# A change to a kernel

A Trainium2 kernel in Tile. Each change is traced through the code before it is run; then its result is given, and at the end why.

## The inputs

From the reference program:

~~~python
D_MODEL = 1024
BATCH = 1
SEQ = 512
DEPTH = 2
N_A_LAYERS = DEPTH // 2
N_B_LAYERS = DEPTH - N_A_LAYERS
A_HEADS = 16
A_HEAD_DIM = D_MODEL // A_HEADS
A_QKV_WIDTH = 3 * A_HEADS * A_HEAD_DIM
Q_BLOCK = 128
B_GROUPS = ((128, 1), (512, 4), (2048, 16))
B_N_GROUPS = len(B_GROUPS)
B_HEADS_PER_GROUP = 8
B_HEAD_DIM = 64
B_WINDOW_STEPS = 128
B_Q_WIDTH = B_N_GROUPS * B_HEADS_PER_GROUP * B_HEAD_DIM
B_OUT_WIDTH = B_HEADS_PER_GROUP * B_HEAD_DIM
B_KV_WIDTH = 2 * B_Q_WIDTH
ALIBI_TOTAL_HEADS = B_N_GROUPS * B_HEADS_PER_GROUP
D_FF = 2816
CONV_WIDTH = 3
RMS_EPS = 1e-6
CHUNK = 64
N_EVEN = (DEPTH + 1) // 2
N_ODD = DEPTH // 2
EPS = 1e-6
ROPE_THETA = 10000.0
GM_GROUPS = 4
GM_GROUP_DIM = 128
GM_WIDTH = GM_GROUPS * GM_GROUP_DIM
GM_BLOCK = 128
MLA_HEADS = 8
MLA_Q_RANK = 384
MLA_KV_RANK = 256
MLA_NOPE = 64
MLA_ROPE = 32
MLA_V = 64
MLA_QK = MLA_NOPE + MLA_ROPE
ATTN_BLOCK = 128
EVEN_IN = 2 * GM_WIDTH + MLA_Q_RANK + MLA_KV_RANK + MLA_ROPE
RET_HEADS = 4
def setup_inputs(seed=0):
    out = dict(first_inputs(seed))
    for name, value in second_inputs(seed + 1).items():
        if name != "x":
            out[name + "_2"] = value
    return out
def setup_inputs(seed=0):
    import zlib
    import numpy as np
    out = dict(_drawn_inputs(seed))
    spreads = {}
    factors = {'mla_q_a_norm_2': 4.993,
     'mla_kv_a_norm_2': 3.434,
     'mla_q_norm_2': 4.904,
     'mla_k_norm_2': 5.011,
     'gm_v_norm_2': 3.221,
     'gm_b_s_2': 2.843,
     'ret_out_norm_2': 3.09}
    for name, (base, spread) in spreads.items():
        noise = np.random.default_rng([zlib.crc32(name.encode()), seed]).standard_normal(out[name].shape)
        drawn = base * np.exp(spread * noise) if base else spread * noise
        out[name] = __import__('jax').numpy.asarray(drawn.astype(out[name].dtype))
    for name, factor in factors.items():
        out[name] = (out[name] * factor).astype(out[name].dtype)
    return out
~~~

## The kernel

This version passes the check below. Parts that the changes do not touch are left out, as marked.

~~~python
import math
from contextlib import ExitStack
import numpy as np
import concourse.bass as bass
import concourse.tile as tile
from concourse import mybir
F32 = mybir.dt.float32
F32R = mybir.dt.float32r
BF16 = mybir.dt.bfloat16
AF = mybir.ActivationFunctionType
ALU = mybir.AluOpType
AX = mybir.AxisListType
P = 128
T = 512
NT = T // P
D = 1024
KD = D // P
EPS = 1e-6
NEG = -1.0e30
DFF = 2816
KF = DFF // P
CHUNK = 1024
B_ORDER = [((0, 1), (0, 2)), ((1, 1), (1, 2)), ((0, 0), (1, 0))]
B_ORDER += [((2, 0), (3, 0)), ((2, 1), (2, 2)), ((3, 1), (3, 2))]
B_FILL = [5.2] * 4 + [7.8] * 4 + [5.2] * 2 + [3.5] * 6 + [2.6] * 8 + [5.2] * 4 + [2.6] * 4
class Plan:
    def __init__(self, nc, pool, raws, splits):
        self.nc, self.pool = nc, pool
        self.raws, self.splits = raws, splits
        self.order, self.at, self.loaded, self.done = [], 0, 0, 0
        self.raw, self.parts = {}, {}
    def add(self, key, ap, kt, cols, gain=None, k0=0):
        kc = max(1, CHUNK // cols)
        for k0 in range(k0, kt, kc):
            k1 = min(kt, k0 + kc)
            self.order.append(((key, k0), ap[:, k0 * cols : k1 * cols], k1 - k0, cols, gain))
    def _load(self, i):
        _, ap, kc, cols, _ = self.order[i]
        t = self.pool.tile([P, CHUNK], F32, tag="raw", name=f"raw{i}", bufs=self.raws)
        self.nc.sync.dma_start(out=t[:, : kc * cols], in_=ap)
        self.raw[i] = t
    def _split(self, i):
        (_, k0), _, kc, cols, gain = self.order[i]
        n = kc * cols
        raw = self.raw.pop(i)
        hi = self.pool.tile([P, CHUNK], F32R, tag="whi", name=f"whi{i}", bufs=self.splits)
        lo = self.pool.tile([P, CHUNK], F32R, tag="wlo", name=f"wlo{i}", bufs=self.splits)
        if gain is None:
            self.nc.scalar.copy(hi[:, :n], raw[:, :n])
            self.nc.vector.tensor_sub(lo[:, :n], raw[:, :n], hi[:, :n].bitcast(F32))
        else:
            for k in range(kc):
                c = slice(k * cols, (k + 1) * cols)
# ... lines 54 to 60 left out
    def load(self, i):
        while self.loaded < min(len(self.order), i + 1, self.done + self.raws):
            self._load(self.loaded)
            self.loaded += 1
    def ahead(self, i, splits=None):
        n = len(self.order)
        while self.done < min(n, i + (splits or self.splits)):
            self.load(self.done + self.raws)
            self._split(self.done)
            self.done += 1
        self.load(self.done + self.raws)
    def take(self, key, k0):
        i = self.at
        assert self.order[i][0] == (key, k0), (self.order[i][0], (key, k0))
        self.ahead(i)
        self.at += 1
        hi, lo, kc, cols = self.parts.pop(i)
        return [
            (hi[:, k * cols : (k + 1) * cols], lo[:, k * cols : (k + 1) * cols]) for k in range(kc)
        ]
class Kernel:
    def __init__(self, ctx, tc, a, out, stop=None):
        self.ctx, self.tc, self.nc, self.a, self.out = ctx, tc, tc.nc, a, out
        self.stop = stop
    def ps(self, tag, name):
        return self.psum.tile([P, T], F32, tag=tag, name=name, bufs=4)
    def mm3(self, out, w, x, start, stop):
        mm = self.nc.tensor.matmul
        mm(out, w[0], x[0], start=start, stop=False)
        mm(out, w[0], x[1], start=False, stop=False)
        mm(out, w[1], x[0], start=False, stop=stop)
    def split(self, hi, lo, src):
        self.nc.scalar.copy(hi, src)
        self.nc.vector.tensor_sub(lo, src, hi.bitcast(F32))
    def vec(self, name, k=0, n=1):
        if name == "fg":
            return self.fg[:, k : k + n]
        at, _ = VEC[name]
        return self.vecs[:, at + k : at + k + n]
    def proj(self, key, kt, cols, rhs, evac, hooks=None, widths=None):
        widths = widths or [P] * (cols // P)
        pss = [self.ps("pj", f"pj_{key}_{i}") for i in range(len(widths))]
        yield from self.rows(key, pss, widths, 0, kt, kt, cols, rhs, evac, hooks)
    @staticmethod
    def take_out(evac, pss, i):
        if i < len(pss) - 1:
            next(evac, None)
        else:
            for _ in evac:
                pass
# ... lines 111 to 128 left out
    def proj_tok(self, key, kt, cols, lhs, evac, hooks=None, toks=None, tag="pj"):
        pss = [self.ps(tag, f"pt_{key}_{i}") for i in range(NT)]
        toks = toks or [slice(t * P, (t + 1) * P) for t in range(NT)]
        kc = max(1, CHUNK // cols)
        out = evac(pss)
# ... lines 134 to 140 left out
                    mm = self.nc.tensor.matmul
                    o = pss[t][:, :cols]
                    mm(o, x[0], w[0], start=(k == 0), stop=False)
                    mm(o, x[0], w[1], start=False, stop=False)
                    mm(o, x[1], w[0], start=False, stop=(k == kt - 1))
                    if k == kt - 1:
                        self.take_out(out, pss, t)
                    yield 0.65 * cols / T
            if hooks and k0 in hooks:
                hooks[k0]()
    def run(self, gen, every=4):
        for n, _ in enumerate(gen):
            if n % every == every - 1:
                self.idle()
    def flush(self):
        while self.pending:
            self.idle()
    @staticmethod
    def drive(main, fill):
        gate, ended = None, False
        def step():
            nonlocal gate, ended
            gate = None
            try:
                v = next(fill)
            except StopIteration:
                ended = True
                return 0.0
            if callable(v):
                gate, v = v, 0.0
            return v
        got = 0.0
        for need in main:
            if callable(need):
                while not need():
                    assert not ended and (gate is None or gate())
                    got += step()
                continue
            got -= need
            while not ended and got < 0 and (gate is None or gate()):
                got += step()
            if ended or got < 0:
                got = 0.0
        while not ended:
            assert gate is None or gate()
            step()
    @staticmethod
    def chain(*gens):
        for g in gens:
            yield from g
    def idle(self):
        if self.pending:
            try:
                next(self.pending[0])
            except StopIteration:
                self.pending.pop(0)
    def new_norm(self, two=False):
        self.acc = self.xp.tile([P, T], F32, tag="acc", name=self.nm("acc"))
        if two:
            self.acc2 = self.xp.tile([P, T], F32, tag="rsb", name=self.nm("acc2"))
        self.xh = self.xp.tile([P, KD, T], F32R, tag="xh", name=self.nm("xh"))
        self.xl = self.xp.tile([P, KD, T], F32R, tag="xl", name=self.nm("xl"))
    def nm(self, s):
        self.n += 1
        return f"{s}_{self.n}"
    def x_ready(self, j, gain):
        if gain == "end":
            self.nc.gpsimd.dma_start(out=self.out[j * P : (j + 1) * P, :], in_=self.x[:, j, :])
            return
        self.x_parts(j, gain)
        self.x_squares(j, gain)
    def x_parts(self, j, gain):
        xj, hi, lo = self.x[:, j, :], self.xh[:, j, :], self.xl[:, j, :]
        if gain is None:
            self.split(hi, lo, xj)
            return
        g = self.vec(gain, j)
        self.nc.scalar.activation(hi, xj, AF.Copy, scale=g)
        self.nc.vector.scalar_tensor_tensor(
            out=lo, in0=xj, scalar=g, in1=hi.bitcast(F32), op0=ALU.mult, op1=ALU.subtract
        )
    def x_squares(self, j, gain):
# ... lines 223 to 225 left out
        if gain == "fg":
            sums.append((self.acc2, self.vec("fin", j)))
        for acc, scale in sums:
            if j == 0:
                nc.scalar.activation(acc, xj, AF.Square, scale=scale)
            else:
                sq = self.xp.tile([P, T], F32, tag="sq", name=self.nm("sq"))
                nc.scalar.activation(sq, xj, AF.Square, scale=scale)
                nc.vector.tensor_add(acc, acc, sq)
    def sum_cols(self, acc, name):
        ps = self.ps("ax", name)
        for t in range(NT):
            self.nc.tensor.matmul(
                ps[:, t : t + 1], acc[:, t * P : (t + 1) * P], self.ones[:, 0:1],
                start=True, stop=True,
            )
        return ps[:, :NT]
    def rsqrt(self, out, src, scale, shape):
        ms = self.sp.tile(list(shape), F32, tag="ms", name=self.nm("ms"))
        self.nc.vector.tensor_scalar(ms, src, scale, EPS, op0=ALU.mult, op1=ALU.add)
        n = math.prod(shape[1:])
        self.nc.gpsimd.tensor_tensor(out, ms, self.mhalf[:, :n], op=ALU.pow)
    def norm_cols(self):
        self.rsc = self.sp.tile([P, NT], F32, tag="rsc", name=self.nm("rsc"))
        self.rsqrt(self.rsc, self.sum_cols(self.acc, self.nm("ssc")), 1.0 / D, (P, NT))
    def spread(self, cols, out):
        ps = self.ps("ax", self.nm("spread"))
        for t in range(NT):
            self.nc.tensor.matmul(
                ps[:, t * P : (t + 1) * P], cols[:, t : t + 1].to_broadcast([P, P]), self.ident,
                start=True, stop=True,
            )
        self.nc.scalar.copy(out, ps)
    def norm_rows(self):
        self.rsb = self.xp.tile([P, T], F32, tag="rsb", name=self.nm("rsb"))
        self.spread(self.rsc, self.rsb)
    def add_to_x(self, j, ps):
        self.nc.vector.tensor_add(self.x[:, j, :], self.x[:, j, :], ps)
    def build(self):
        nc, tc, ctx, a = self.nc, self.tc, self.ctx, self.a
        self.n, self.pending = 0, []
        pool = lambda name, **k: ctx.enter_context(tc.tile_pool(name=name, bufs=1, **k))
        self.cp, self.xp = pool("const"), pool("xp")
        self.sp = ctx.enter_context(tc.tile_pool(name="small", bufs=3))
        wp = pool("w")
        self.psum = pool("psum", space=bass.MemoryType.PSUM)
        self.plan = Plan(nc, wp, 3, 3)
        cp = self.cp
        self.x = self.xp.tile([P, KD, T], F32, name="x")
        self.vecs = cp.tile([P, a["vecs"].shape[1]], F32, name="vecs")
        nc.sync.dma_start(out=self.vecs, in_=a["vecs"])
        self.ident = cp.tile([P, P], F32, name="ident")
        nc.gpsimd.dma_start(out=self.ident, in_=a["ident"])
        self.identb = cp.tile([P, P], BF16, name="identb")
        nc.vector.tensor_copy(self.identb, self.ident)
        self.ones = cp.tile([P, 1], F32, name="ones")
        nc.vector.memset(self.ones, 1.0)
        self.mhalf = cp.tile([P, 64], F32, name="mhalf")
        nc.vector.memset(self.mhalf, -0.5)
        self.fg = cp.tile([P, KD], F32, name="fg")
        nc.vector.tensor_mul(self.fg, self.vec("fin", 0, KD), self.vec("nm0", 0, KD))
        add = self.plan.add
        add("a_v0", a["a_v"][0], KD, 512)
# ... lines 289 to 293 left out
        self.plan_ffn("up0", "dn0")
        kv, mix = lambda k: self.vec("kv", k), lambda k: self.vec("mix1", k)
        add_v = lambda g: add(f"b_v{g}", a["b_v"][g], KD, 512, kv)
        def add_qk(pairs):
            name = "".join(f"{p}{g}" for p, g in pairs)
            for n, gain in (("q", mix), ("k", kv)):
                add(f"b_{n}{name}", a[f"b_{n}"][B_ORDER.index(pairs)], KD, 256, gain)
# ... lines 301 to 321 left out
        for h in range(4):
            if h > 1:
                self.plan_odd_out(h - 2)
            for n in "qk":
                add(f"o_{n}{h}", a[f"o_{n}"][h], KD, 256)
            add(f"o_v{h}", a["o_v"][h], KD, 512)
# ... lines 328 to 365 left out
    def finish(self):
        for j in range(KD):
            self.nc.sync.dma_start(out=self.out[j * P : (j + 1) * P, :], in_=self.x[:, j, :])
    def plan_out(self, name, kt, late):
        ap = self.a[name]
        for g in range(2):
            self.plan.add(f"{name}{g}", ap[g], kt - late, 256)
        for g in range(2):
            self.plan.add(f"{name}{g}", ap[g], kt, 256, k0=kt - late)
        for g in range(2, 4):
            self.plan.add(f"{name}{g}", ap[g], kt, 256)
    def out_proj(self, name, kt, late, o, gain):
        def evac(g):
            def f(pss):
                for i, ps in enumerate(pss):
                    self.add_to_x(2 * g + i, ps)
                    self.x_ready(2 * g + i, gain)
                    yield
            return f
        pss = {g: [self.ps("pj", f"{name}_{g}_{i}") for i in range(2)] for g in range(2)}
        def part(g, k0, k1):
            yield from self.rows(
                f"{name}{g}", pss[g], [P, P], k0, k1, kt, 256, lambda k, f: o(k), evac(g)
            )
        def first():
            for g in range(2):
                yield from part(g, 0, kt - late)
        def rest():
            for g in range(2):
                yield from part(g, kt - late, kt)
            for g in range(2, 4):
                yield from self.proj(f"{name}{g}", kt, 256, lambda k, f: o(k), evac(g))
        return first(), rest()
    def xrhs(self, k, f=0):
        return self.xh[:, k, :], self.xl[:, k, :]
    def attend(self, pool, name, pairs, score, value, out, step, ready, early=None, rows=None):
        nc = self.nc
        PT, Ps = {}, {}
        def scores(p, qi):
            n = (qi + 1) * P
            scs = [self.ps("ax", f"asc{name}{p}_{qi}_{h}") for h in range(2)]
            for h in range(2):
                score(p, h, qi, scs[h])
            m = self.sp.tile([P, 2], F32, tag="am", name=self.nm("am"))
            l = self.sp.tile([P, 2], F32, tag="al", name=self.nm("al"))
            scale = rows(p, qi) if rows else None
            for h in range(2):
                pt = pool.tile([P, T], F32, tag=f"ap{h}", name=f"ap{name}{p}_{qi}_{h}", bufs=2)
                c = slice(h, h + 1)
                nc.vector.tensor_reduce(m[:, c], scs[h][:, :n], axis=AX.X, op=ALU.max, negate=True)
                if rows:
                    nc.vector.tensor_mul(m[:, c], m[:, c], scale[:, c])
                nc.scalar.activation(
                    pt[:, :n], scs[h][:, :n], AF.Exp, bias=m[:, c], accum_out=l[:, c],
                    scale=scale[:, c] if rows else 1.0,
                )
                Ps[p, qi, h] = pt
            r = self.sp.tile([P, 2], F32, tag="ar", name=self.nm("ar"))
# ... lines 424 to 427 left out
        def turn(p, qi):
            if qi == 0:
                PT[p] = pool.tile([P, 20, P], F32, tag="apt", name=f"apt_{name}{p}")
# ... lines 431 to 433 left out
                tp = self.ps("ax", f"atp{name}{p}_{qi}_{h}")
# ... lines 435 to 448 left out
        def values(p):
            pv = self.ps("ax", f"apv{name}{p}")
            pt = PT.pop(p)
            for kj in range(NT):
                for h in range(2):
                    b = 16 - 4 * kj if h else 5 * kj
                    nc.tensor.matmul(
                        pv[64 * h : 64 * h + 64, kj * P :], value(p, h, kj),
                        pt[:, b : b + NT - kj, :].rearrange("p b q -> p (b q)"),
                        start=(kj == 0), stop=(kj == NT - 1),
                    )
            self.split(*out(p), pv)
# ... lines 461 to 480 left out
    def phase_a(self):
        nc, tc = self.nc, self.tc
        with ExitStack() as ctx:
            pool = ctx.enter_context(tc.tile_pool(name="pa", bufs=1))
            V = pool.tile([P, NT, D], F32, name="aV")
            oh = pool.tile([P, KD, T], F32R, name="aoh")
            ol = pool.tile([P, KD, T], F32R, name="aol")
            sel = pool.tile([P, 16], F32, name="asel")
            nc.gpsimd.dma_start(out=sel, in_=self.a["sel"])
            tri0 = pool.tile([P, P], F32, name="atri0")
            nc.gpsimd.dma_start(out=tri0, in_=self.a["tri"])
            tri = pool.tile([P, P], BF16, name="atri")
            nc.vector.tensor_copy(tri, tri0)
            ck = pool.tile([P, T], F32R, name="ack")
            nc.vector.memset(ck.bitcast(F32), 0.0)
            def evac_v(g):
                def f(pss):
                    for t in range(NT):
                        nc.scalar.activation(
                            V[:, t, g * T : (g + 1) * T], pss[t], AF.Copy, scale=self.rsc[:, t : t + 1]
                        )
                        yield
                return f
            def evac_f(pss):
                yield
                ps = pss[0][:16, :]
                t = lambda n: pool.tile([16, T], F32, tag=f"f{n}", name=f"f{n}")
# ... lines 508 to 525 left out
            KB = [pool.tile([P, T], F32R, name=f"akb{i}") for i in range(4)]
# ... lines 527 to 529 left out
            def proj_qk(p):
                def evac(pss):
                    t = [pool.tile([P, T], F32, tag=f"f{i}", name=f"aqk{p}_{i}") for i in range(2)]
# ... lines 533 to 538 left out
                    tiles = lambda h, names: [
                        pool.tile([P, T], F32R, tag=f"a{n}{h}", name=f"a{n}{p}_{h}", bufs=2)
                        for n in names
                    ]
                    def queries(h):
                        r, s = slice(64 * h, 64 * h + 64), 2 * p + h
                        qa, qb = qk[p, h] = tiles(h, ("qa", "qb"))
                        nc.gpsimd.tensor_copy(qb[high, :], sel[high, s : s + 1].to_broadcast([64, T]))
                        nc.scalar.copy(qa[low, :], t[0][r, :])
                        nc.vector.tensor_sub(qb[low, :], t[0][r, :], qa[low, :].bitcast(F32))
                        yield
                        nc.scalar.copy(qa[high, :], t[0][r, :])
                        yield
                    def keys(h):
                        r = slice(64 * h, 64 * h + 64)
                        (ka,), kb = tiles(h, ("ka",)), KB[2 * (p % 2) + h]
                        nc.scalar.copy(ka[low, :], t[1][r, :])
                        nc.vector.tensor_sub(ka[high, :], t[1][r, :], ka[low, :].bitcast(F32))
                        yield
                        nc.scalar.copy(kb[low, :], t[1][r, :])
                        qk[p, h] += ka, kb
                    started.add(p)
                    self.pending.append(self.chain(*(f(h) for h in range(2) for f in (queries, keys))))
                return self.proj(f"a_qk{p}", KD, 256, self.xrhs, evac)
            def score(p, h, qi, ps):
                qa, qb, ka, kb = qk[p, h]
                n = (qi + 1) * P
                q = slice(qi * P, n)
                nc.tensor.matmul(ps[:, :n], qa[:, q], ka[:, :n], start=True, stop=False)
                nc.tensor.matmul(ps[:, :n], qb[:, q], kb[:, :n], start=False, stop=False)
                nc.tensor.matmul(ps[:, q], self.identb, tri, start=False, stop=True)
            started, done = set(), set()
            self.run(proj_qk(0))
            self.run(self.pending.pop())
            def ready(p):
                if p not in started:
                    return False
                while (p, 1) not in qk or len(qk[p, 1]) < 4:
                    self.idle()
                return True
            def out(p):
                done.add(p)
                return oh[:, p, :], ol[:, p, :]
            begin, rest = self.out_proj("a_o", KD, 1, lambda k: (oh[:, k, :], ol[:, k, :]), "ffn0")
            def late():
                yield lambda: 6 in done
                yield from begin
# ... lines 586 to 595 left out
    def plan_ffn(self, up, dn):
        for i in range(KF):
            self.plan.add(f"{up}_{i}", self.a[up][i], KD, 256)
        self.plan_out(dn, KF, 2)
    def ffn(self, up, dn, conv, gain):
        nc, tc = self.nc, self.tc
        with ExitStack() as ctx:
            pool = ctx.enter_context(tc.tile_pool(name=f"p_{up}", bufs=1))
            mh = pool.tile([P, KF, T], F32R, name=f"mh_{up}")
            ml = pool.tile([P, KF, T], F32R, name=f"ml_{up}")
            first = {}
            def filtered(c, ps, ft):
                u = pool.tile([P, T], F32, tag="u", name=self.nm(f"u{conv}"), bufs=2)
                w = [self.vec(f"cw{conv}", tap * 2 * KF + ft) for tap in range(3)]
                nc.vector.tensor_mul(u, ps, self.rsb)
                nc.scalar.activation(c, u, AF.Identity, scale=w[2], bias=self.vec(f"cb{conv}", ft))
                for s in (1, 2):
                    nc.vector.scalar_tensor_tensor(
                        out=c[:, s:], in0=u[:, : T - s], scalar=w[2 - s], in1=c[:, s:],
                        op0=ALU.mult, op1=ALU.add,
                    )
            def evac(i):
                half, k = i % 2, i - i % 2
                gate = (half == 1) == (conv is not None)
                def f(pss):
                    c = pool.tile([P, 2, T], F32, tag=f"c{half}", name=f"c_{up}_{i}")
# ... lines 622 to 648 left out
    def phase_b(self):
        nc, tc = self.nc, self.tc
        NB = 3
        with ExitStack() as ctx:
            pool = ctx.enter_context(tc.tile_pool(name="pb", bufs=1))
            tile_ = lambda shape, dt, tag, name=None, bufs=1: pool.tile(
                list(shape), dt, tag=tag, name=name or tag, bufs=bufs
            )
            V = tile_((P, NB, NT, T), F32, "bV")
# ... lines 658 to 664 left out
            def norm_cols():
                ps = self.ps("ax", "b_ssc")
                for o in range(2):
                    for t in range(NT):
                        sl = every4[t] if o else slice(t * P, (t + 1) * P)
                        c = o * NT + t
                        nc.tensor.matmul(
                            ps[:, c : c + 1], self.acc[:, sl], self.ones[:, 0:1], start=True, stop=True
                        )
                self.rsc = self.sp.tile([P, 2 * NT], F32, tag="rsc8", name="b_rsc")
                self.rsqrt(self.rsc, ps[:, : 2 * NT], 1.0 / D, (P, 2 * NT))
            def evac_v(g):
                def f(pss):
                    for t in range(NT):
                        c = t + (NT if g else 0)
                        nc.scalar.activation(V[:, g, t, :], pss[t], AF.Copy, scale=self.rsc[:, c : c + 1])
                        yield
                return f
            qk, have = {}, set()
            def proj_v(g, hooks=None):
                toks = every4 if g else None
                yield from self.proj_tok(f"b_v{g}", KD, 512, self.xrhs, evac_v(g), hooks, toks)
                have.add(g)
# ... lines 688 to 716 left out
            def scores(u):
                p, g, h, blocks = units[u]
                Q, K = qk["q", p, g], qk["k", p, g]
                r = slice(64 * h, 64 * h + 64)
                ps = self.ps("ax", f"bs{u}")
# ... lines 722 to 761 left out
            def turn(u):
                p, g, h, blocks = units[u]
                s = live.pop(u)
                n = P * sum(len(ks) for _, ks in blocks)
                tp = self.ps("ax", f"bt{u}")
                for b in range(n // P):
                    nc.tensor.transpose(tp[:, b * P : (b + 1) * P], s[:, b * P : (b + 1) * P], self.ident)
                pt = tile_((P, T), F32, "bpt", f"bpt{u}", bufs=2)
                nc.scalar.copy(pt[:, :n], tp[:, :n])
                live[u] = pt
# ... lines 772 to 775 left out
                    pvs[p, g] = self.ps("ax", f"bpv{p}_{g}")
# ... lines 777 to 799 left out
                    ps = self.ps("ax", f"bma{p}_{g}")
# ... lines 801 to 808 left out
                ps = self.ps("ax", f"bmb{p}")
# ... lines 810 to 835 left out
                ps = self.ps("ax", f"bmc{p}")
# ... lines 837 to 845 left out
                    ps = self.ps("ax", f"bmd{p}_{g}")
# ... lines 847 to 858 left out
            def attend():
                n = len(units)
                for u in range(n + 2):
                    step = B_FILL[min(u, n - 1)] / 3
                    if u < n:
                        nxt = units[min(u + 1, n - 1)][:2]
                        yield lambda: ("k", *nxt) in qk
                        scores(u)
                    self.idle()
                    yield step
                    if 0 < u <= n:
                        turn(u - 1)
                    self.idle()
                    yield step
                    if u > 1:
                        p, g = units[u - 2][:2]
                        yield lambda: g in have
                        values(u - 2)
                        if last[p] == u - 2:
                            self.pending.append(merge(p))
                    yield step
                while self.pending:
                    self.idle()
                    yield step
            def late():
                yield lambda: 2 in merged
                yield from begin
# ... lines 886 to 888 left out
            qks = [proj_qk(pairs) for pairs in B_ORDER[1:]]
            fill = self.chain(*qks[:2], proj_v(0), *qks[2:], late())
            self.drive(attend(), fill)
            self.new_norm()
            self.run(rest)
    def phase_even(self):
        nc, tc = self.nc, self.tc
        H, QK, R = 8, 96, 32
        with ExitStack() as ctx:
            pool = ctx.enter_context(tc.tile_pool(name="pe", bufs=1))
            tile_ = lambda shape, dt, tag, name=None, bufs=1: pool.tile(
                list(shape), dt, tag=tag, name=name or tag, bufs=bufs
            )
            def load(name, shape, tag=None, bufs=1):
                t = tile_(shape, F32, tag or f"e_{name}", f"e_{name}", bufs)
                nc.gpsimd.dma_start(out=t, in_=self.a[f"e_{name}"])
                return t
# ... lines 906 to 912 left out
            nc.vector.memset(maskb[:64, 64:], NEG)
            qcol = tile_((P, 1), F32, "e_qcol")
            nc.vector.tensor_scalar(qcol, self.vec("qn"), QK**-0.5, None, op0=ALU.mult)
            rs1b = tile_((P, T), F32, "ap1", "e_rs1b", 2)
            def norm_cols():
                s1 = self.sum_cols(self.acc, "e_ss1")
                s2 = self.sum_cols(self.acc2, "e_ss2")
                t = lambda n: tile_((P, NT), F32, n)
                self.rs1, q, rs2, self.rsc = t("e_rs1"), t("e_q"), t("e_rs2"), t("e_rsc")
                self.rsqrt(self.rs1, s1, 1.0 / D, (P, NT))
                nc.vector.tensor_mul(q, self.rs1, self.rs1)
                nc.vector.tensor_mul(q, q, s2)
                self.rsqrt(rs2, q, 1.0 / D, (P, NT))
                nc.vector.tensor_mul(self.rsc, self.rs1, rs2)
# ... lines 927 to 930 left out
            def evac_c(g):
                def f(pss):
                    for i, ps in enumerate(pss):
# ... lines 934 to 940 left out
                        c = tile_((P, T), F32, "e_t", f"e_cf{n}", bufs=3)
                        nc.vector.tensor_mul(c, ps, self.rsb)
                        acc = accs[n >= 3]
                        if n in (0, 3):
                            nc.scalar.square(acc, c)
                        else:
                            sq = tile_((P, T), F32, "e_t", f"e_sq{n}", bufs=3)
                            nc.scalar.square(sq, c)
                            nc.vector.tensor_add(acc, acc, sq)
                        gain = self.vec("qa", n) if n < 3 else self.vec("kva", n - 3)
                        hi = c_all[:, 0, n, :]
                        nc.scalar.activation(hi, c, AF.Copy, scale=gain)
# ... lines 953 to 958 left out
            def norm_rows():
                self.norm_rows()
                self.spread(self.rs1, rs1b)
                def normed():
                    for j in range(KD):
                        xj = self.x[:, j, :]
                        nc.vector.scalar_tensor_tensor(
                            out=xj, in0=xj, scalar=self.vec("fin", j), in1=rs1b,
                            op0=ALU.mult, op1=ALU.mult,
                        )
                        yield
                self.pending.append(normed())
            keep = []
            held = lambda pss: keep.extend(pss) or iter(())
            self.run(self.proj("e_c0", KD, 256, self.xrhs, held, {4: norm_cols}))
            first = {0: lambda: (norm_rows(), self.run(evac_c(0)(keep)))}
            self.run(self.proj("e_c1", KD, 256, self.xrhs, evac_c(1), first))
            tabs = [
                self.xp.tile([P, NT, 4, 16], F32, tag="acc", name="e_tabq"),
# ... lines 978 to 989 left out
            def latent_cols():
                for i, n in enumerate((384, 256)):
                    self.rsqrt(rl[i], self.sum_cols(accs[i], f"e_ssl{i}"), 1.0 / n, (P, NT))
                ps = self.ps("ax", "e_kpe")
                for t in range(NT):
                    nc.tensor.transpose(
                        ps[:, t * R : (t + 1) * R], kT["pe"][:, t * P : (t + 1) * P], self.ident[:R, :R]
                    )
                nc.scalar.copy(kpe, ps[:, : NT * R].rearrange("p (t r) -> p t r", r=R))
# ... lines 999 to 1003 left out
            def evac_v(pss):
                for t, ps in enumerate(pss):
                    nc.scalar.activation(
                        v[:, t], ps.rearrange("p (g c) -> p g c", c=P), AF.Gelu_apprx_tanh,
                        scale=self.rsc[:, t : t + 1],
                    )
                    yield
            def v_sums():
                for t in range(NT):
                    sq = tile_((P, 4, P), F32, "e_t", f"e_sv{t}", bufs=3)
                    nc.vector.tensor_mul(sq, v[:, t], v[:, t])
                    nc.vector.tensor_reduce(sv[:, t], sq, axis=AX.X, op=ALU.add)
                    yield
                self.rsqrt(rv, sv, 1.0 / P, (P, NT, 4))
            def v_scaled():
                for t in range(NT):
                    nc.vector.tensor_mul(v[:, t], v[:, t], rv[:, t, :, None].to_broadcast([P, 4, P]))
                    yield
            def gating():
                for g in range(4):
                    ps = self.ps("pj", f"e_g{g}")
                    for n in range(NT):
                        nc.tensor.matmul(
                            ps[:, n * P : (n + 1) * P], v[:, n, g, :], ws[:, g, :], start=True, stop=True
                        )
                    nc.vector.scalar_tensor_tensor(
                        out=s[:, g], in0=ps.rearrange("p (n t) -> p n t", t=P), scalar=self.vec("gmv", g),
                        in1=bias[:, g : g + 1, :].to_broadcast([P, NT, P]), op0=ALU.mult, op1=ALU.add,
                    )
                    yield 0.9
            def evac_u(g):
                def f(pss):
                    for i, ps in enumerate(pss):
                        n = 2 * g + i
                        c = tile_((P, T), F32, "e_t", f"e_u{n}", bufs=3)
                        nc.vector.tensor_mul(c, ps, self.rsb)
                        self.pending.append(gated_u(n, c))
                        yield
                return f
            def gated_u(n, c):
                t = tile_((P, T), F32, "e_t", f"e_ut{n}", bufs=3)
                nc.scalar.square(t, c)
                yield
                nc.vector.tensor_scalar(t, t, 0.044715, 1.0, op0=ALU.mult, op1=ALU.add)
                nc.vector.tensor_mul(t, t, c)
                nc.scalar.activation(t, t, AF.Tanh, scale=math.sqrt(2.0 / math.pi))
                yield
                yield
                nc.vector.scalar_tensor_tensor(
                    out=c, in0=t, scalar=1.0, in1=c, op0=ALU.add, op1=ALU.mult
                )
                nc.vector.scalar_tensor_tensor(
                    out=c, in0=c, scalar=0.5, in1=s[:, n].rearrange("p n t -> p (n t)"),
                    op0=ALU.mult, op1=ALU.mult,
                )
                nc.scalar.copy(ah[:, 0, n, :], c)
                yield
                yield
                nc.vector.tensor_sub(ah[:, 1, n, :], c, ah[:, 0, n, :].bitcast(F32))
            q = tile_((P, NT, H, QK), F32, "e_qt")
            k = tile_((P, NT, H, QK), F32, "e_kt")
            V = tile_((P, NT, T), F32, "e_V")
            lat = lambda at: lambda n: (c_all[:, 0, at + n, :], c_all[:, 1, at + n, :])
            def rotate(out1, out2, x1, x2, tab, shape, name):
# ... lines 1068 to 1072 left out
                    tile_((P, T), F32, "e_t", f"e_rot{name}{i}", bufs=3)[:, :n].rearrange(pat, **kw)
# ... lines 1074 to 1081 left out
                nc.vector.tensor_add(out2, t[1], t[0])
            def squares(i, src, t, g, w):
                sq = tile_((P, 4, QK), F32, "e_t", f"e_sqt{i}{t}{g}", bufs=3)
                nc.scalar.square(sq[:, :, :w], src)
                nc.vector.tensor_reduce(ss[:, i, t, 4 * g : 4 * g + 4], sq[:, :, :w], axis=AX.X, op=ALU.add)
            ready = set()
            four = [slice(0, 4), slice(4, 8)]
            def query_sums(g):
                hs = four[g]
                for t in range(NT):
                    squares(0, q[:, t, hs], t, g, QK)
                    yield
                self.rsqrt(rh[:, 0, :, hs], ss[:, 0, :, hs], 1.0 / QK, (P, NT, 4))
            def queries(g):
                hs = four[g]
                tab = lambda n: tabs[0][:, :, None, n, :].to_broadcast([P, NT, 4, 16])
                x1, x2 = q[:, :, hs, 64:80], q[:, :, hs, 80:96]
                rotate(x1, x2, x1, x2, tab, (NT, 4, 16), f"q{g}")
                yield
            def shared():
                sq = tile_((P, NT, R), F32, "e_t", "e_sqp", bufs=3)
                nc.scalar.square(sq, kpe)
                nc.vector.tensor_reduce(sp, sq, axis=AX.X, op=ALU.add)
                x1, x2 = kpe[:, :, :16], kpe[:, :, 16:]
                rotate(x1, x2, x1, x2, lambda n: tabs[1][:, :, n, :], (NT, 16), "k")
                yield
            def key_sums(g):
                hs = four[g]
                for t in range(NT):
                    squares(1, k[:, t, hs, :64], t, g, 64)
                    if t % 2:
                        yield
                nc.vector.tensor_add(
                    ss[:, 1, :, hs], ss[:, 1, :, hs], sp[:, :, None].to_broadcast([P, NT, 4])
                )
                self.rsqrt(rh[:, 1, :, hs], ss[:, 1, :, hs], 1.0 / QK, (P, NT, 4))
            def keys(g):
                hs = four[g]
                r = rh[:, 1, :, hs, None]
                for t in range(0, NT, 2):
                    two = slice(t, t + 2)
                    nc.vector.tensor_mul(
                        k[:, two, hs, :64], k[:, two, hs, :64], r[:, two].to_broadcast([P, 2, 4, 64])
                    )
                    yield
                for t in range(NT):
                    nc.vector.tensor_mul(
                        k[:, t, hs, 64:], kpe[:, t, None, :].to_broadcast([P, 4, R]),
                        r[:, t].to_broadcast([P, 4, R]),
                    )
                    if t % 2:
                        yield
                ready.add(g)
            sp = tile_((P, NT), F32, "e_sp")
            def evac_q(g):
                def f(pss):
                    for t, ps in enumerate(pss):
                        nc.scalar.activation(
                            q[:, t, four[g], :], ps[:, :384].rearrange("p (h d) -> p h d", d=QK),
                            AF.Copy, scale=rl[0][:, t : t + 1],
                        )
                        if t < NT - 1:
                            yield
                return f
            def evac_k(pss):
                for t, ps in enumerate(pss):
                    nc.scalar.activation(
                        k[:, t, :, :64], ps.rearrange("p (h d) -> p h d", d=64),
                        AF.Copy, scale=rl[1][:, t : t + 1],
                    )
                    yield
            def evac_V(pss):
                for t, ps in enumerate(pss):
                    nc.scalar.activation(V[:, t, :], ps, AF.Copy, scale=rl[1][:, t : t + 1])
                    yield
            def tok(key, kt, cols, at, evac, tag):
                self.run(self.proj_tok(key, kt, cols, lat(at), evac, tag=tag), 2)
            self.run(self.proj_tok("e_v", KD, 512, self.xrhs, evac_v, {2: latent_cols}))
            self.flush()
            self.pending += [shared(), v_sums()]
            tok("e_uq0", 3, 384, 0, evac_q(0), "ax")
            self.pending.append(query_sums(0))
            tok("e_ukv0", 2, 512, 3, evac_k, "pj")
            self.pending += [key_sums(0), v_scaled(), queries(0), keys(0)]
            tok("e_ukv1", 2, 512, 3, evac_V, "ax")
            tok("e_uq1", 3, 384, 0, evac_q(1), "pj")
            while any(g.__name__ == "v_scaled" for g in self.pending):
                self.idle()
            self.run(gating(), 1)
            self.flush()
            self.pending += [key_sums(1), query_sums(1), queries(1), keys(1)]
            bh = tile_((P, 2, 5, T), F32R, "e_c", "e_b")
            heads = {}
            def turned(p, h):
                for n, src, col in (("q", q, qcol), ("k", k, self.vec("kn"))):
                    ps = self.ps("ax", f"e_{n}p{p}{h}")
                    for t in range(NT):
                        nc.tensor.transpose(
                            ps[:QK, t * P : (t + 1) * P], src[:, t, 2 * p + h, :], self.ident
                        )
                    o = tile_((QK, T), F32, f"e_{n}T", f"e_{n}T{p}{h}", 3)
                    nc.scalar.activation(o, ps[:QK, :], AF.Copy, scale=col[:QK])
                    heads[p, h, n] = o
            done = set()
            def score(p, h, qi, ps):
                n = (qi + 1) * P
                nc.tensor.matmul(
                    ps[:, :n], heads[p, h, "q"][:, qi * P : n], heads[p, h, "k"][:, :n],
                    start=True, stop=False,
                )
                nc.tensor.matmul(ps[:, qi * P : n], self.identb, maskb, start=False, stop=True)
            def early(p, qi):
                if qi > 1 and p < 3:
                    while (p + 1) // 2 not in ready:
                        self.idle()
                    turned(p + 1, qi - 2)
            def out(p):
                done.add(p)
                return bh[:, 0, p, :], bh[:, 1, p, :]
            value = lambda p, h, kj: V[:, kj, (2 * p + h) * 64 : (2 * p + h + 1) * 64]
            def o(n):
                t, i = (ah, n) if n < 4 else (bh, n - 4)
                return t[:, 0, i, :], t[:, 1, i, :]
            for h in range(2):
                turned(0, h)
            begin, rest = self.out_proj("e_o", KD, 1, o, "nf0")
            def gated():
                yield lambda: 2 in done
                self.flush()
                yield from begin
            us = [self.proj(f"e_u{g}", KD, 256, self.xrhs, evac_u(g)) for g in range(2)]
            fill = self.chain(*us, gated())
            main = self.attend(
                pool, "e", 4, score, value, out, 1.3, lambda p: True, early,
                lambda p, qi: rh[:, 0, qi, 2 * p : 2 * p + 2],
            )
            self.drive(main, fill)
            self.new_norm()
            self.run(rest)
    def plan_odd_out(self, h):
        for g in range(4):
            self.plan.add(f"o_o{h}{g}", self.a["o_o"][4 * h + g], 4, 256)
    def phase_odd(self):
        nc, tc = self.nc, self.tc
        H = 4
        with ExitStack() as ctx:
            pool = ctx.enter_context(tc.tile_pool(name="po", bufs=1))
            tile_ = lambda shape, dt, tag, name=None, bufs=1: pool.tile(
                list(shape), dt, tag=tag, name=name or tag, bufs=bufs
            )
            trig = tile_((P, 2, T), F32, "o_trig")
            nc.gpsimd.dma_start(out=trig, in_=self.a["o_trig"])
            parts, decay = {}, {}
            def proj(h):
# ... lines 1236 to 1255 left out
                def evac_v(pss):
                    o = tile_((P, 2, NT, T), F32R, "o_v", f"o_v{h}")
                    for t, ps in enumerate(pss):
                        c = tile_((P, T), F32, "o_t", f"o_vt{h}{t}", 4)
                        nc.scalar.activation(c, ps, AF.Copy, scale=self.rsc[:, t : t + 1])
                        self.split(o[:, 0, t, :], o[:, 1, t, :], c)
                        if t < NT - 1:
                            yield
                    parts["v", h] = o
                def evac_g(g):
                    def f(pss):
                        if g == 0:
                            parts["g", h] = tile_((P, 4, T), F32, "o_g", f"o_g{h}")
                        o = parts["g", h]
                        for i, ps in enumerate(pss):
                            nc.vector.tensor_mul(o[:, 2 * g + i, :], ps, self.rsb)
                            if i == 0:
                                yield
                        og = o[:, 2 * g : 2 * g + 2, :]
                        nc.scalar.activation(og, og, AF.Silu)
                    return f
                key = lambda n: f"o_{n}{h}"
                if h == 0:
                    keep = []
                    def rows():
                        self.norm_rows()
                        for i in range(2):
                            nc.vector.tensor_mul(trig[:, i, :], trig[:, i, :], self.rsb)
                        self.run(evac_rot("q")(keep))
                    yield from self.proj(
                        key("q"), KD, 256, self.xrhs, lambda pss: keep.extend(pss) or iter(()),
                        {4: self.norm_cols},
                    )
                    yield from self.proj(key("k"), KD, 256, self.xrhs, evac_rot("k"), {0: rows})
                else:
                    for n in "qk":
                        yield from self.proj(key(n), KD, 256, self.xrhs, evac_rot(n))
                yield from self.proj_tok(key("v"), KD, 512, self.xrhs, evac_v)
# ... lines 1294 to 1296 left out
            def retain(h):
                q, k, v = (parts.pop((n, h)) for n in "qkv")
                d = decay.pop(h)
                wh = tile_((P, 10, P), F32R, "o_wh", f"o_wh{h}")
                wl = tile_((P, 10, P), F32R, "o_wl", f"o_wl{h}")
                spans = []
                at = 0
                for j in range(NT):
                    n = T - j * P
                    ps = self.ps("ax", f"o_s{h}{j}")[:, :n]
# ... lines 1307 to 1312 left out
                    self.split(w[0], w[1], t)
                    spans.append((j, w))
                    at += NT - j
                    yield 1.5
# ... lines 1317 to 1319 left out
                for e in range(4):
                    ps = self.ps("ax", f"o_pv{h}{e}")
# ... lines 1322 to 1325 left out
                    if e == 0:
                        nc.scalar.square(acc, ps)
                    else:
                        sq = tile_((P, T), F32, "o_t", f"o_sq{h}{e}", 4)
                        nc.scalar.square(sq, ps)
# ... lines 1331 to 1333 left out
                rc = self.sp.tile([P, NT], F32, tag="rsc", name=f"o_rc{h}")
# ... lines 1335 to 1337 left out
                self.spread(rc, rb)
                g = parts.pop(("g", h))
                oh = tile_((P, 2, 4, T), F32R, "o_o", f"o_o{h}")
                for e in range(4):
                    ge = g[:, e, :]
                    nc.vector.tensor_mul(ge, ge, rb)
                    nc.vector.scalar_tensor_tensor(
                        out=ge, in0=o[:, e, :], scalar=self.vec("ret", 4 * h + e), in1=ge,
                        op0=ALU.mult, op1=ALU.mult,
                    )
# ... lines 1348 to 1350 left out
            def out_proj(h):
                o = outs.pop(h)
                def evac(g):
                    def f(pss):
                        for i, ps in enumerate(pss):
                            j = 2 * g + i
                            self.add_to_x(j, ps)
                            if h == H - 1:
                                self.x_ready(j, "nf1")
                            yield
                    return f
                for g in range(4):
                    yield from self.proj(
                        f"o_o{h}{g}", 4, 256, lambda k, f: (o[:, 0, k, :], o[:, 1, k, :]), evac(g)
                    )
            self.run(proj(0))
            self.drive(retain(0), proj(1))
            for h in range(1, H):
                self.drive(
                    retain(h), self.chain(out_proj(h - 1), *([proj(h + 1)] if h + 1 < H else []))
                )
            self.new_norm()
            self.run(out_proj(H - 1))
VEC = {}
def _vec_layout():
    at = 0
    for name, n in (
        ("mix0", 8), ("ffn0", 8), ("mix1", 8), ("kv", 8), ("ffn1", 8), ("fin", 8),
        ("nm0", 8), ("nf0", 8), ("nm1", 8), ("nf1", 8),
        ("cw0", 132), ("cb0", 44), ("cw1", 132), ("cb1", 44), ("bf", 1),
        ("qa", 3), ("kva", 2), ("gmv", 4), ("qn", 1), ("kn", 1), ("ret", 16),
    ):
        VEC[name] = (at, n)
        at += n
    return at
NVEC = _vec_layout()
def _cols(v):
    v = np.asarray(v)
    return v.reshape(-1, P).T
def _pack(w, groups):
    kt = w.shape[0] // P
    out = []
    for ranges in groups:
        g = np.concatenate([w[:, lo:hi] for lo, hi in ranges], axis=1)
        out.append(g.reshape(kt, P, -1).transpose(1, 0, 2).reshape(P, -1))
    return np.ascontiguousarray(np.stack(out))
def _even(n, c, at=0):
    return [[(at + i * c, at + (i + 1) * c)] for i in range(n)]
def _trig(half):
    f = np.float32
    inv = f(10000.0) ** (-np.arange(half, dtype=f) / f(half))
    ang = np.arange(T, dtype=f)[:, None] * inv[None, :]
    return np.cos(ang).astype(f), np.sin(ang).astype(f)
def layouts(i):
# ... lines 1405 to 1418 left out
    BQ = 3 * 512
# ... lines 1420 to 1434 left out
    for n, (at, g, c) in {"q": (0, 4, 256), "k": (1024, 4, 256), "v": (2048, 4, 512), "g": (4096, 8, 256)}.items():
# ... lines 1436 to 1501 left out
def make(arrays, stop=None):
    import concourse.bacc as bacc
    nc = bacc.Bacc("TRN2", target_bir_lowering=False, num_devices=1)
    aps = {
        n: nc.dram_tensor(f"in_{n}", v.shape, mybir.dt.from_np(v.dtype), kind="ExternalInput").ap()
        for n, v in arrays.items()
    }
    out = nc.dram_tensor("out_x", (D, T), F32, kind="ExternalOutput").ap()
    with tile.TileContext(nc) as tc, ExitStack() as ctx, tc.manual_schedule():
        Kernel(ctx, tc, aps, out, stop).build()
    return nc
def kernel(**inputs):
    from concourse.bass_utils import run_bass_kernel_spmd
    arrays = layouts({n: np.asarray(v) for n, v in inputs.items()})
    nc = make(arrays)
    r = run_bass_kernel_spmd(nc, [{f"in_{n}": v for n, v in arrays.items()}], core_ids=[0])
    return np.ascontiguousarray(r.results[0]["out_x"].T)[None]
~~~

## The check

Each version is built for the chip and then run in the instruction-level simulator with its race detector on. The run must end, and the outputs must be finite and agree with the reference within bounds. A version can fail by a data race, a semaphore race, a deadlock, NaN or inf, wrong values, a read of memory that it has not written, or a refusal by the build. The simulator fills memory that was never written with NaN and refuses most reads of bytes that still belong to an earlier tile. Tile gives a tile its slot at its first write; tiles of one tag take their slots in the order in which the code first writes them, while other ready work may be reordered; a deadlock over slots is found when the kernel is built. The race detector takes semaphore waits and drains, with what follows from them, as order. Queue order serves between TensorE's matmuls and transposes, except in the row-tile case below; on another engine it does not order a compute instruction's write after an earlier compute instruction's read, whatever the distance. It also counts as data races, when nothing orders them, two engines on one PSUM bank and 32-partition quadrant, reads included; two matmuls from different row tiles of one tiling mode into one bank and quadrant; and two Pool instructions in which different Q7 cores both read or both write the same 16 partitions, the cores being counted from each operand's start partition. A wait on an engine's compute instruction covers its earlier compute instructions. Most reads of SBUF or PSUM bytes last written under another tensor's name are refused, padding included.

## Change 1, to the kernel above

~~~diff
--- before.py
+++ after.py
@@ -153,7 +153,7 @@
             if n % every == every - 1:
                 self.idle()
     def flush(self):
-        while self.pending:
+        while self.urgent or self.pending:
             self.idle()
     @staticmethod
     def drive(main, fill):
@@ -189,11 +189,11 @@
         for g in gens:
             yield from g
     def idle(self):
-        if self.pending:
-            try:
-                next(self.pending[0])
-            except StopIteration:
-                self.pending.pop(0)
+        for todo in (self.urgent, self.pending):
+            if todo:
+                if next(todo[0], self) is self:
+                    todo.pop(0)
+                return
     def new_norm(self, two=False):
         self.acc = self.xp.tile([P, T], F32, tag="acc", name=self.nm("acc"))
         if two:
@@ -263,7 +263,7 @@
         self.nc.vector.tensor_add(self.x[:, j, :], self.x[:, j, :], ps)
     def build(self):
         nc, tc, ctx, a = self.nc, self.tc, self.ctx, self.a
-        self.n, self.pending = 0, []
+        self.n, self.urgent, self.pending = 0, [], []
         pool = lambda name, **k: ctx.enter_context(tc.tile_pool(name=name, bufs=1, **k))
         self.cp, self.xp = pool("const"), pool("xp")
         self.sp = ctx.enter_context(tc.tile_pool(name="small", bufs=3))
@@ -1037,7 +1037,7 @@
                         n = 2 * g + i
                         c = tile_((P, T), F32, "e_t", f"e_u{n}", bufs=3)
                         nc.vector.tensor_mul(c, ps, self.rsb)
-                        self.pending.append(gated_u(n, c))
+                        self.urgent.append(gated_u(n, c))
                         yield
                 return f
             def gated_u(n, c):
@@ -1168,12 +1168,11 @@
             while any(g.__name__ == "v_scaled" for g in self.pending):
                 self.idle()
             self.run(gating(), 1)
-            self.flush()
-            self.pending += [key_sums(1), query_sums(1), queries(1), keys(1)]
             bh = tile_((P, 2, 5, T), F32R, "e_c", "e_b")
             heads = {}
-            def turned(p, h):
-                for n, src, col in (("q", q, qcol), ("k", k, self.vec("kn"))):
+            def turned(p, h, names="qk"):
+                for n in names:
+                    src, col = (q, qcol) if n == "q" else (k, self.vec("kn"))
                     ps = self.ps("ax", f"e_{n}p{p}{h}")
                     for t in range(NT):
                         nc.tensor.transpose(
@@ -1202,9 +1201,20 @@
             def o(n):
                 t, i = (ah, n) if n < 4 else (bh, n - 4)
                 return t[:, 0, i, :], t[:, 1, i, :]
-            for h in range(2):
-                turned(0, h)
             begin, rest = self.out_proj("e_o", KD, 1, o, "nf0")
+            def start():
+                while any(g.__name__ == "queries" for g in self.pending):
+                    self.idle()
+                    yield 1.3
+                for h in range(2):
+                    turned(0, h, "q")
+                while 0 not in ready:
+                    self.idle()
+                    yield 1.3
+                for h in range(2):
+                    turned(0, h, "k")
+                self.pending += [key_sums(1), query_sums(1), queries(1), keys(1)]
+                yield 1.3
             def gated():
                 yield lambda: 2 in done
                 self.flush()
@@ -1212,10 +1222,10 @@
             us = [self.proj(f"e_u{g}", KD, 256, self.xrhs, evac_u(g)) for g in range(2)]
             fill = self.chain(*us, gated())
             main = self.attend(
-                pool, "e", 4, score, value, out, 1.3, lambda p: True, early,
+                pool, "e", 4, score, value, out, 1.6, lambda p: True, early,
                 lambda p, qi: rh[:, 0, qi, 2 * p : 2 * p + 2],
             )
-            self.drive(main, fill)
+            self.drive(self.chain(start(), main), fill)
             self.new_norm()
             self.run(rest)
     def plan_odd_out(self, h):
~~~

### Trace

1. The diff, in order.
 - `flush` now loops on `self.urgent or self.pending`.
 - `idle` serves `urgent` first, then `pending`, one `next` per call, with `self` as the sentinel.
 - `build` creates `self.urgent`.
 - `evac_u` appends `gated_u(n, c)` to `urgent`; this touches tag `e_t` (3 slots).
 - The flush after `gating()` and the early queueing of the group-1 generators go; `turned` takes `names` (tags `e_qT`, `e_kT`, `ax`).
 - `start()` is new: it drains `queries(0)` and `keys(0)`, turns heads 0 and 1, then queues group 1.
 - The step goes from 1.3 to 1.6, and `drive` gets `chain(start(), main)`.

2. `idle`: `next(todo[0], self) is self` holds only on exhaustion. Every queued generator yields bare, so it gives None. The entry is popped in the call that ends it, as before. `return` follows the first non-empty list. In phases A and B `urgent` stays empty, so behaviour there is unchanged. No generator in either list calls `idle`, so there is no re-entry. Closed.

3. Who is pending when `start` begins? The `v_scaled` loop leaves `queries(0)` and `keys(0)`, with everything queued earlier popped. `gating` yields 4 times under `every=1`, so 4 idles. `queries(0)` has one yield, so 2 calls. `keys(0)` has 2 + 2 yields, so 5 calls; 2 are spent, 3 remain. `start` finds no `queries`, turns q for heads 0 and 1, idles three times with a yield of 1.3 each, and the third runs `ready.add(0)`. It then turns k and queues four generators. Even if the counts differ, both loops are conditioned on the actual state. If `pending` emptied, would `while 0 not in ready` spin? No: the final call of `keys(0)` adds 0 before popping.

4. Are the bytes for `turned(0, h, "q")` written? `evac_q(0)` wrote q, and `queries(0)` rotated 64:96 in place. It is exhausted by then, so program order puts the rotation before the transposes and Tile tracks the dependency. For k, `keys(0)` wrote both 0:64 and 64:96 for heads 0 to 3. `rh[:, 0, qi, 0:2]` comes from `query_sums(0)`, which stood ahead of `v_scaled` in the list. Written. The operands are the same as before: fp32 transposes into PSUM and a ScalarE copy out with a [96, 1] scale.

5. Group 1: does `early` at p = 1 see finished data? It loops `while (p + 1) // 2 not in ready`, and idles drain `urgent`, then `key_sums(1)`, `query_sums(1)`, `queries(1)`, `keys(1)` in that order. At p = 0 the index is 0, already ready. These four are queued in `start`, before any `early` call, so the loop ends. `rh[:, 0, :, 4:8]` is complete before heads 4 and up are scored at p = 2. Closed.

6. `e_t` against pending work: can a held `c` starve `rotate`? `c` is written and `gated_u` appended in the same `evac_u` step, and pending generators run only once `urgent` is empty. Each `squares` or `rotate` allocation is consumed within its own step: its tiles do not cross a yield in the printed users. The body of `rotate` is partly left out, but `queries` calls it whole before yielding. So pending work meets no live `c`. This closes through the priority in `idle`.

7. `e_t` among the gated units themselves. `evac_u(0)` writes c0, c1; `gated_u(0)` writes t0: three live. Its last `tensor_sub` precedes t1, so t1 gets a slot. Then `evac_u(1)` writes c2, c3. If `gated_u(1)` is unfinished then, c1, t1, c2 hold all three slots and c3 blocks on instructions coded later: a build-time deadlock. `gated_u` has 5 yields, so 6 calls; two units need 12 idles between the evacuations of `e_u0` and `e_u1`.

8. How many idles are available? `rows` and the idles inside `attend` are left out. `proj_tok` prices three matmuls at 0.65 for 512 columns; at that price `e_u1` with 8 x 2 groups is 10.4. At step 1.6 that is 6 or 7 main steps, against 8 at 1.3. In the earlier version the list held 3 + 5 + 2 + 5 = 15 calls ahead of 12 for the first two gated units. All had to be nearly done when `c3` arrived, after 20.8, about 16 steps at 1.3. One idle per step gives 16; the rate is guessed at about two. Two per step over 6 or 7 steps gives 12 to 14, against 12 needed. At that guessed rate it fits with almost no margin, and this rests on an estimated price for `rows`.

9. `e_u0` evacuation: `start` gives about 4 yields of 1.3, or 5.2, then there are about 3 steps of 1.6. `key_sums(1)` may be part-way, but its `sq` is done. c0 and c1 take free slots.

10. Last units: c2, c3 and t2, t3 repeat the three-slot pattern, with no later `evac_u`. `gated()` waits for `2 in done`, then `flush` drains both lists before `begin` reads `ah`. So `ah` is complete before `o(n)` reads it.

11. PSUM and tags: `turned` allocates one `ax` tile at a time and copies it out at once; `e_qT` and `e_kT` are separate tags with 3 slots, two used in `start`, in head order as before. Splitting q from k only interleaves two tags. `pj` projections run beside them in other banks; two live tiles never share a bank. `bh` in tag `e_c` is first written by `values(0)`, coded after the last projection reading `c_all`. Tile supplies the semaphores, so removing the flush removes no wait, only an order of issue.

12. `start` yields numbers, so `drive` treats them as needs; the fill's only callable waits on `2 in done`, which main sets. `Plan.take` order depends on the fill alone and is unchanged. The `e_u` path has its inputs: `s` from `gating`, `self.rsb` from the norm.

13. Weighing. Data order holds everywhere: each reader follows its writer by `ready`, by list order or by the flush. The riskiest new access is c3 in `e_t`; the `urgent` priority makes the two earlier units finish first, by a guessed count of 12 to 14 against 12. A slot deadlock is the remaining danger; a pass is the likelier forecast.

Verdict before the run: it passes the check (chance of passing: 73 in 100).

### Result

The version passed the check.

## Why change 1 passed

A near version deadlocked:

~~~text
DeadlockException: Deadlock detected!
Tile raw236_10889 (needed by I-10890, InstDMACopy from kernel.py::40) is waiting for a slot of tag 'raw' of pool 'w' (bufs=3); all of that tag's slots are held by raw233_10559, raw234_10640, raw235_10712.
Tile e_rotq12_10819 (needed by I-10822, InstTensorTensor from kernel.py::1079) is waiting for a slot of tag 'e_t' of pool 'pe' (bufs=3); all of that tag's slots are held by e_rotq10_10817, e_rotq11_10818, e_u0_10762.
Tile e_kp11_10874 (needed by I-10875, InstMatmult from kernel.py::1178) is waiting for a slot of tag 'ax' of pool 'psum' (bufs=4); all of that tag's slots are held by asce0_3_0_10847, asce0_3_1_10848, atpe0_1_1_10836, e_qp11_10867.
[cut]
~~~

From that version to this one:

~~~diff
--- before.py
+++ after.py
@@ -154,5 +154,5 @@
                 self.idle()
     def flush(self):
-        while self.pending:
+        while self.urgent or self.pending:
             self.idle()
     @staticmethod
@@ -190,9 +190,9 @@
             yield from g
     def idle(self):
-        if self.pending:
-            try:
-                next(self.pending[0])
-            except StopIteration:
-                self.pending.pop(0)
+        for todo in (self.urgent, self.pending):
+            if todo:
+                if next(todo[0], self) is self:
+                    todo.pop(0)
+                return
     def new_norm(self, two=False):
         self.acc = self.xp.tile([P, T], F32, tag="acc", name=self.nm("acc"))
@@ -264,5 +264,5 @@
     def build(self):
         nc, tc, ctx, a = self.nc, self.tc, self.ctx, self.a
-        self.n, self.pending = 0, []
+        self.n, self.urgent, self.pending = 0, [], []
         pool = lambda name, **k: ctx.enter_context(tc.tile_pool(name=name, bufs=1, **k))
         self.cp, self.xp = pool("const"), pool("xp")
@@ -1038,5 +1038,5 @@
                         c = tile_((P, T), F32, "e_t", f"e_u{n}", bufs=3)
                         nc.vector.tensor_mul(c, ps, self.rsb)
-                        self.pending.append(gated_u(n, c))
+                        self.urgent.append(gated_u(n, c))
                         yield
                 return f
~~~

The tight place is tag `e_t`, with `bufs=3`. `evac_u` writes a `c` into it and leaves it live until `gated_u` finishes. `rotate` takes several tiles of the same tag inside one step of `queries(1)`.

In the near version `self.pending.append(gated_u(n, c))` put the consumer behind the group-1 generators. The message shows the result: `e_rotq12_10819` waits while `e_rotq10_10817`, `e_rotq11_10818` and `e_u0_10762` hold all three slots. The work that would free `e_u0` was coded later, so the build found a cycle. The `raw` and `ax` waits are likely its consequences.

The deciding rule comes from the stated check: tiles of one tag are first written in code order. Here `self.urgent.append(gated_u(n, c))`, with `for todo in (self.urgent, self.pending):` and its `return`, keeps `queries(1)` from starting while any gated unit is unfinished. `rotate` therefore never meets a live `c`.

The kernel before change 1 also used a plain FIFO. It queued the group-1 generators before the attention began, so likely `queries(1)` had run before `c0` was written.

The second tight place, `c3` against `gated_u(1)`, also held, as the build found no cycle.

On a chip. No chip run of this version is shown, and a pass in the simulator leaves that open.

The trace in hindsight. Step 6 decided it: it asked "can a held `c` starve `rotate`?" and closed that with the priority in `idle`, exactly what the near run shows.

Step 7 is false in one count. `gated_u` reads `t` for the last time in its fourth call, so `t1` gives up its slot there, and `c1`, `c2` and `c3` then fit. `c3` needs six calls of the first unit and four of the second: 10 idles, not 12. Steps 8 and 13 carry the 12 on. The other recounts agree: 3 + 5 + 2 + 5 = 15 calls, 6 per gated unit, 3 calls left in `keys(0)`.

Step 8 is a guess: the price of `rows` and the idles in `attend` are left out. Its rate of two per step is not shown either. With 10 in place of 12, its guessed 12 to 14 calls are enough. The pass settles that doubt, though not the margin. Step 2's claims that every queued generator yields bare and none calls `idle` also rest on `merge`, left out. Step 6 did not count the tiles of `rotate`; the message shows at least three.

To carry over. When deferred work holds a slot of a small tag, check that its consumer is issued before any other queued work that needs several slots of that tag. Recheck this when queued generators are moved later.
